# A change to a kernel

A Trainium2 kernel in Tile for eight cores. Each change is traced through the code before it is run; then its result is given, and at the end why.

## The inputs

From the reference program:

~~~python
D_MODEL = 2048
BATCH = 1
SEQ = 512
DEPTH = 1
CHUNK = 64
Q_BLOCK = 2 * CHUNK
MIX_WIDTH = D_MODEL
ATTN_WIDTH = MIX_WIDTH // 2
ATTN_HEADS = 8
ATTN_HEAD_DIM = ATTN_WIDTH // ATTN_HEADS
LRU_WIDTH = MIX_WIDTH - ATTN_WIDTH
LRU_BLOCKS = 8
LRU_BLOCK_DIM = LRU_WIDTH // LRU_BLOCKS
CONV_WIDTH = 4
LRU_C = 8.0
OFF_Q = 0
OFF_K = OFF_Q + ATTN_WIDTH
OFF_V = OFF_K + ATTN_WIDTH
OFF_F = OFF_V + ATTN_WIDTH
OFF_LX = OFF_F + ATTN_HEADS
OFF_LY = OFF_LX + LRU_WIDTH
IN_COLS = OFF_LY + LRU_WIDTH
PEER_HEADS = 8
PEER_N_KEYS = 128
PEER_N_EXPERTS = PEER_N_KEYS * PEER_N_KEYS
PEER_QUERY_DIM = 256
PEER_HALF = PEER_QUERY_DIM // 2
PEER_TOPK = 16
PEER_TOKEN_BLOCK = 128
N_ADA = 6
EPS = 1e-6
kernel_name = 'hymba_fox_rglru_peer_adaln'
_drawn_inputs = setup_float32
def setup_float32(seed: int = 0) -> dict:
    key = jax.random.key(0)
    ks = jax.random.split(key, 26)
    f32 = jnp.float32
    L, D = DEPTH, D_MODEL
    def nrm(k, shape, scale):
        return jax.random.normal(k, shape, f32) * scale
    a0 = jax.random.uniform(ks[12], (L, LRU_WIDTH), f32, 0.9, 0.999) ** (1.0 / LRU_C)
    return {
        'x': nrm(ks[0], (BATCH, SEQ, D), 1.0),
        'c': nrm(ks[1], (BATCH, D), 1.0),
        'w_ada': nrm(ks[2], (L, D, N_ADA * D), 0.5 * D ** -0.5),
        'b_ada': nrm(ks[3], (L, N_ADA * D), 0.01),
        'g_mix': 1.0 + nrm(ks[4], (L, D), 0.05),
        'w_in': nrm(ks[5], (L, D, IN_COLS), D ** -0.5),
        'b_f': jax.random.uniform(ks[6], (L, ATTN_HEADS), f32, 1.0, 4.0),
        'conv_w': nrm(ks[7], (L, CONV_WIDTH, LRU_WIDTH), CONV_WIDTH ** -0.5),
        'conv_b': nrm(ks[8], (L, LRU_WIDTH), 0.01),
        'lru_w_a': nrm(ks[9], (L, LRU_BLOCKS, LRU_BLOCK_DIM, LRU_BLOCK_DIM), LRU_BLOCK_DIM ** -0.5),
        'lru_b_a': nrm(ks[10], (L, LRU_WIDTH), 0.01),
        'lru_w_x': nrm(ks[11], (L, LRU_BLOCKS, LRU_BLOCK_DIM, LRU_BLOCK_DIM), LRU_BLOCK_DIM ** -0.5),
        'lru_b_x': nrm(ks[13], (L, LRU_WIDTH), 0.01),
        'lru_lambda': jnp.log(a0) - jnp.log1p(-a0),
        'g_attn_out': 1.0 + nrm(ks[14], (L, ATTN_WIDTH), 0.05),
        'g_lru_out': 1.0 + nrm(ks[15], (L, LRU_WIDTH), 0.05),
        'w_out': nrm(ks[16], (L, MIX_WIDTH, D), MIX_WIDTH ** -0.5),
        'g_ffn': 1.0 + nrm(ks[17], (L, D), 0.05),
        'peer_w_q': nrm(ks[18], (L, D, PEER_HEADS * PEER_QUERY_DIM), D ** -0.5),
        'peer_k1': nrm(ks[19], (L, PEER_HEADS, PEER_N_KEYS, PEER_HALF), PEER_HALF ** -0.5),
        'peer_k2': nrm(ks[20], (L, PEER_HEADS, PEER_N_KEYS, PEER_HALF), PEER_HALF ** -0.5),
        'peer_u': nrm(ks[21], (L, PEER_N_EXPERTS, D), D ** -0.5),
        'peer_v': nrm(ks[22], (L, PEER_N_EXPERTS, D), 1.0),
        'g_final': 1.0 + nrm(ks[23], (D,), 0.05),
    }
def setup_float32(seed=0):
    import zlib
    import numpy as np
    out = dict(_drawn_inputs(seed))
    spreads = {}
    factors = {'conv_b': 3.893,
     'lru_b_a': 39.652,
     'lru_b_x': 8.0,
     'g_attn_out': 2.847,
     'g_lru_out': 2.672}
    for name, (base, spread) in spreads.items():
        noise = np.random.default_rng([zlib.crc32(name.encode()), seed]).standard_normal(out[name].shape)
        drawn = base * np.exp(spread * noise) if base else spread * noise
        out[name] = __import__('jax').numpy.asarray(drawn.astype(out[name].dtype))
    for name, factor in factors.items():
        out[name] = (out[name] * factor).astype(out[name].dtype)
    return out
def setup_inputs():
    return {k: jnp.asarray(v).astype(jnp.bfloat16) for k, v in setup_float32(0).items()}
~~~

## The kernel

This version passes the check below. Parts that the changes do not touch are left out, as marked.

~~~python
import numpy as np
import concourse.bass as bass
import concourse.tile as tile
from concourse import mybir
F32 = mybir.dt.float32
BF = mybir.dt.bfloat16
U32 = mybir.dt.uint32
ALU = mybir.AluOpType
ACT = mybir.ActivationFunctionType
AX = mybir.AxisListType
GROUPS = [list(range(8))]
A8 = ("core_a", "core_b", "hbm")
EPS = 1e-6
NEG = -1.0e30
def input_shard_spec():
    return {
        "conv_w": (None, None, A8),
        "conv_b": (None, A8),
        "lru_w_a": (None, A8, None, None),
        "lru_b_a": (None, A8),
        "lru_w_x": (None, A8, None, None),
        "lru_b_x": (None, A8),
# ... lines 23 to 32 left out
def _consts():
    p = np.arange(128)
    ident = np.eye(128, dtype=np.float32)
    ones = np.ones((128, 128), np.float32)
    mask = np.where(p[None, :] <= p[:, None], 0.0, NEG).astype(np.float32)
    bs = (p[:, None] % 32 == p[None, :] % 32).astype(np.float32)
    return np.concatenate([ident, ones, mask, bs], 1)
def _consts_bf():
    import ml_dtypes
    p = np.arange(128)
    ident = np.eye(128)
    iota = np.tile(p[None, :], (128, 1)).astype(np.float64)
    m = np.arange(32)
    sela = (p[:, None] % 16 == m[None, :]).astype(np.float64)
    ones = np.ones((128, 32))
    tri = p[:, None] <= p[None, :]
    return np.concatenate([ident, iota, sela, ones, tri, np.ones((128, 128))], 1).astype(ml_dtypes.bfloat16)
def _band():
    import ml_dtypes
    x = np.arange(960)
    return (x[:, None] - 448 == np.arange(64)[None, :]).astype(ml_dtypes.bfloat16)
def kernel(tc, ins, outs):
    nc = tc.nc
    x, c, w_ada, b_ada = ins["x"], ins["c"], ins["w_ada"], ins["b_ada"]
    out = outs[0]
    V, S, G, P = nc.vector, nc.scalar, nc.gpsimd, nc.tensor
# ... lines 59 to 63 left out
    with ExitStack() as es:
# ... lines 65 to 72 left out
        def bank(shape=(128, 512), dt=F32):
            t = ps.tile(list(shape), dt, tag="b", name="pb")
            return t
        def blkt(shape, dt=BF):
            return blk.tile(shape, dt, tag="blk", name="blk")
        cf = cp.tile([128, 512], F32, name="cf")
        cb = cp.tile([128, 576], BF, name="cb")
        c_r = cp.tile([16, 128], BF, name="c_r")
# ... lines 81 to 83 left out
        maskf, bsf = cf[:, 256:384], cf[:, 384:512]
        identb, iotab, sela = cb[:, 0:128], cb[:, 128:256], cb[:, 256:288]
        onesb, trib, allb = cb[:, 288:320], cb[:, 320:448], cb[:, 448:576]
        wada_v = w_ada[0, :, :].rearrange("(k p) (j d) -> p k j d", p=128, j=6)
        def load_ada(j):
            t0 = blkt([128, 8, 256])
            t1 = blkt([128, 8, 256])
            for h, t in ((0, t0), (1, t1)):
                nc.sync.dma_start(out=t[:], in_=wada_v[:, 8 * h:8 * h + 8, j, bass.ds(pid * 256, 256)])
            return t0, t1
        def load_x(i):
            t = blkt([128, 2048])
            nc.sync.dma_start(out=t[:], in_=x[0, 128 * i:128 * i + 128, :])
            xt.append(t)
# ... lines 98 to 102 left out
        brow = cp.tile([1, 6, 256], BF, name="brow")
        nc.sync.dma_start(
            out=brow[:],
            in_=b_ada[0:1, :].rearrange("o (j d) -> o j d", j=6)[:, :, bass.ds(pid * 256, 256)])
        gmixr = cp.tile([1, 256], BF, name="gmixr")
# ... lines 108 to 111 left out
        win = big.tile([128, 16, 641], BF, name="win", tag="S1")
        w_in = ins["w_in"][0, :, :].rearrange("(k p) n -> p k n", p=128)
        def load_win(o, d, n):
            nc.sync.dma_start(out=win[:, :, d:d + n], in_=w_in[:, :, bass.ds(pid * n + o, n)])
        load_win(3080, 256, 128)
        def colload(name, src, n=1):
            t = cp.tile([128, n], BF, name=name + "_b")
            with nc.allow_non_contiguous_dma("small"):
                nc.sync.dma_start(out=t[:], in_=src)
            f = cp.tile([128, n], F32, name=name)
            G.tensor_copy(f[:], t[:])
            return f
        def vec(n):
            return ins[n][0, :].rearrange("(p o) -> p o", o=1)
        lam = colload("lam", vec("lru_lambda"))
        cw = colload("cw", ins["conv_w"][0, :, :].rearrange("i c -> c i"), 4)
# ... lines 128 to 130 left out
        lwa = cp.tile([128, 128], BF, name="lwa")
        nc.sync.dma_start(out=lwa[:], in_=ins["lru_w_a"][0, 0, :, :])
        lwx = cp.tile([128, 128], BF, name="lwx")
# ... lines 134 to 138 left out
        bf8 = cp.tile([1, 1], BF, name="bf8")
        nc.sync.dma_start(out=bf8[:], in_=ins["b_f"][0:1, bass.ds(pid, 1)])
        bf8f = cp.tile([1, 1], F32, name="bf8f")
        G.tensor_copy(bf8f[:], bf8[:])
        load_win(0, 0, 128)
        load_win(1024, 128, 128)
        gat = colload("gat", vec("g_attn_out"))
        glr = colload("glr", vec("g_lru_out"))
        R = big.tile([128, 6, 2048], BF, name="R")
        uT = {}
        PEU = (0, 5, 13, 14, 15)
        def load_u(e):
            if e >= 16:
                return
            src = ins["peer_u"][0, 128 * e:128 * e + 128, :]
            if e in PEU:
                nc.sync.dma_start(out=R[:, e % 4, :], in_=src)
                return
            for a in range(4):
                nc.sync.dma_start(out=R[32 * a:32 * a + 32, e % 4, :].rearrange("p (g f) -> p g f", g=4),
                                  in_=src[:, 512 * a:512 * a + 512].rearrange("(g i) f -> i g f", g=4))
        def transpose_u(e, engines="AA"):
            ur = R[:, e % 4, :]
            ut = blkt([128, 16, 128])
            uT[e] = ut
            if e in PEU:
                S.copy(ut[:].rearrange("p m (r j) -> p m r j", r=8), ur.rearrange("p (r m j) -> p m r j", r=8, m=16))
                for h in range(2):
                    pb = bank([128, 1024], BF)
                    for k in range(8):
                        P.transpose(pb[:, 128 * k:128 * k + 128], ut[:, 8 * h + k, :], identb)
                    (V.tensor_copy if engines[h] == "V" else S.copy)(ut[:, 8 * h:8 * h + 8, :].rearrange("p k e -> p (k e)"), pb[:])
                load_u(e + 4)
        fills = [(e, g) for e in range(16) if e not in PEU for g in range(4)]
        def fill(n):
            for _ in range(n):
                e, g = fills.pop(0)
                if g == 0:
                    transpose_u(e)
                V.transpose(uT[e][:, :, 32 * g:32 * g + 32],
                            R[:, e % 4, 512 * g:512 * g + 512].rearrange("p (r m j) -> p m r j", r=2, m=16))
                if g == 3:
                    load_u(e + 4)
        gffnr = cp.tile([1, 256], BF, name="gffnr")
        nc.sync.dma_start(out=gffnr[:], in_=ins["g_ffn"][0:1, bass.ds(pid * 256, 256)])
        for j in (2, 4, 3, 5):
            ada[j] = load_ada(j)
        wo = [blkt([128, 8, 256]) for _ in range(2)]
        for h in range(2):
            nc.sync.dma_start(out=wo[h][:], in_=ins["w_out"][0, :, :].rearrange("(k p) n -> p k n", p=128)[:, 8 * h:8 * h + 8, :])
        for e in range(4):
            load_u(e)
        xs = big.tile([128, 4, 256], BF, name="xs")
# ... lines 192 to 196 left out
        kks = cp.tile([128, 2, 128], BF, name="kks")
        nc.sync.dma_start(out=kks[:, 0, :], in_=ins["peer_k1"][0, 0, :, :])
        nc.sync.dma_start(out=kks[:, 1, :], in_=ins["peer_k2"][0, 0, :, :])
        selt = cp.tile([128, 4, 64], BF, name="selt")
        nc.sync.dma_start(out=selt[:], in_=band_d[bass.ds(448 - pid * 64, 512), :].rearrange("(i p) t -> p i t", p=128))
        gfr = cp.tile([128, 512], BF, name="gfr")
        for q in range(4):
            nc.sync.dma_start(out=gfr[32 * q:32 * q + 32, :], in_=ins["g_final"][512 * q:512 * q + 512].rearrange("(o f) -> o f", o=1).to_broadcast([32, 512]))
        ms = tc.manual_schedule(engines={mybir.EngineType.PE, mybir.EngineType.Activation, mybir.EngineType.DVE})
        ms.__enter__()
        eps_c = cp.tile([128, 1], F32, name="eps_c")
        V.memset(eps_c[:], EPS)
        def rsqrt_mean(dst, src, n):
            S.activation(dst, src, ACT.Ln, scale=1.0 / n, bias=eps_c[:])
            S.activation(dst, dst, ACT.Exp, scale=-0.5)
        def hilo(src, w, name):
            t = wk.tile([128, 2, w], BF, name=name)
            V.tensor_copy(t[:, 0, :], src)
            V.tensor_sub(t[:, 1, :], src, t[:, 0, :])
            return t
        def spread(out, hl, i, rhs, start=True, stop=True):
            for b in range(2):
                P.matmul(out, lhsT=hl[:, b, i:i + 1].to_broadcast([128, 128]), rhs=rhs,
                         start=start and b == 0, stop=stop and b == 1)
        def allgather(dst, src, pat="R p f -> S p R f"):
            with tc.collective(replica_groups=GROUPS, shared_outs=[dst], sems=1) as cc:
                (rc,) = cc.sems
                inc = cc.remote_dma_broadcast_einops(dst, src, remote_sem=rc, repeat=pat)
                cc.wait_inc(rc, inc, acquire=[dst])
        def alltoall(dst, src, pat):
            with tc.collective(replica_groups=GROUPS, shared_outs=[dst], sems=1) as cc:
                (rc,) = cc.sems
                inc = cc.remote_dma_broadcast_einops(dst, src, remote_sem=rc, rearrange=pat)
                cc.wait_inc(rc, inc, acquire=[dst])
        pc0 = bank([128, 16], BF)
        P.transpose(pc0[:], c_r[:], identb[0:16, 0:16])
        scf = cp.tile([128, 16], F32, name="scf")
        sct = cp.tile([128, 16], F32, name="sct")
        scb = cp.tile([128, 16], BF, name="scb")
        V.tensor_copy(scf[:], pc0[:])
        S.activation(sct[:], scf[:], ACT.Tanh, scale=0.5)
        V.tensor_scalar(sct[:], sct[:], 1.0, 0.5, ALU.add, ALU.mult)
        V.tensor_mul(scb[:], sct[:], scf[:])
        S.preload_act_table_set("natural_log_exp_and_others")
        def mod_mm(j):
            pm = bank([1, 256])
            for k in range(16):
                P.matmul(pm[:], lhsT=scb[:, k:k + 1], rhs=ada[j][k // 8][:, k % 8, :], start=(k == 0), stop=(k == 15))
            return pm
        def mod_scale(dst, pm, j, g):
            r = wk.tile([1, 256], F32, name="modrow")
            V.tensor_tensor(r[:], pm[:], brow[:, j, :], ALU.add)
            V.scalar_tensor_tensor(dst, r[:], 1.0, g, ALU.add, ALU.mult)
        def to_cols(g, j, name):
            pb = bank([128, 2, 8])
            for h in range(2):
                P.matmul(pb[:, h, :], lhsT=g[:, 256 * j + 128 * h:256 * j + 128 * h + 128], rhs=identf[0:8, 0:8],
                         start=True, stop=True)
            t = cp.tile([128, 16], F32, name=name)
            V.tensor_copy(t[:].rearrange("p (r h) -> p h r", h=2), pb[:])
            return t
        m1 = cp.tile([1, 512], F32, name="m1")
        mod_scale(m1[:, 0:256], mod_mm(1), 1, gmixr[:])
        pm0 = mod_mm(0)
        V.tensor_tensor(m1[:, 256:512], pm0[:], brow[:, 0, :], ALU.add)
        g1 = cp.tile([8, 512], F32, name="g1")
        allgather(g1[:], m1[:], "R p f -> S (R p) f")
        ssx = cp.tile([128, 4], F32, name="ssx")
        rsx = cp.tile([128, 4], F32, name="rsx")
        htt = big.tile([128, 16, 512], BF, name="htt", tag="S2")
        ht = [htt[:, k, :] for k in range(16)]
        def x_stat(i):
            junk = big.tile([128, 2048], BF, name="junk", tag="S3")
            r = rsx[:, i:i + 1]
            S.activation(junk[:], xt[i][:], ACT.Square, accum_out=ssx[:, i:i + 1])
            rsqrt_mean(r, ssx[:, i:i + 1], 2048)
            V.tensor_scalar(xt[i][:], xt[i][:], r, None, ALU.mult)
        def x_tr(i, engines):
            for h in range(2):
                pb = bank([128, 8, 128], BF)
                for k in range(8):
                    P.transpose(pb[:, k, :], xt[i][:, 1024 * h + 128 * k:1024 * h + 128 * k + 128], identb)
                (V.tensor_copy if engines[h] == "V" else S.copy)(htt[:, 8 * h:8 * h + 8, 128 * i:128 * i + 128], pb[:])
        x_stat(0)
        x_stat(1)
# ... lines 282 to 294 left out
        sp = cp.tile([128, 4], F32, name="sp")
# ... lines 296 to 302 left out
        hb = cp.tile([128, 2], F32, name="hb")
        V.tensor_scalar(hb[:, 0:1], lba[:], 0.5, None, ALU.mult)
        V.tensor_scalar(hb[:, 1:2], lbx[:], 0.5, None, ALU.mult)
        def proj(d):
            pb = bank()
            for k in range(16):
                P.matmul(pb[:], lhsT=win[:, k, d:d + 128], rhs=ht[k], start=(k == 0), stop=(k == 15))
            return pb
        def ftile(name):
            return tf.tile([128, 512], F32, name=name, tag="f")
        def htile(name):
            return th.tile([128, 512], BF, name=name, tag="h")
        msg = big.tile([128, 2, 520], BF, name="msg")
# ... lines 316 to 344 left out
        bfc = cp.tile([128, 1], F32, name="bfc")
        V.tensor_copy(bfc[:], bfb[:])
        vn = th.tile([128, 4, 128], BF, name="vn", tag="h")
        fc = wk.tile([128, 4], F32, name="fc", bufs=1)
        for i in range(4):
            pb = bank([128, 129])
            for k in range(16):
                P.matmul(pb[:], lhsT=htt[:, k, 128 * i:128 * i + 128], rhs=win[:, k, 512:641], start=(k == 0), stop=(k == 15))
            S.copy(vn[:, i, :], pb[:, 0:128])
            V.tensor_scalar(fc[:, i:i + 1], pb[:, 128:129], bfc[:], None, ALU.add)
        fa = wk.tile([128, 4], F32, name="fa", bufs=1)
        S.activation(fa[:], fc[:], ACT.Abs)
        S.activation(fa[:], fa[:], ACT.Exp, scale=-1.0)
        S.activation(fa[:], fa[:], ACT.Ln, bias=1.0)
        fm = wk.tile([128, 4], F32, name="fm", bufs=1)
        V.tensor_scalar(fm[:], fc[:], 0.0, None, ALU.min)
        nlf = wk.tile([128, 4], F32, name="nlf", bufs=1)
        V.tensor_sub(nlf[:], fa[:], fm[:])
        nls = wk.tile([128, 3], F32, name="nls", bufs=1)
# ... lines 364 to 367 left out
        nsh = hilo(nls[:], 3, "nsh")
        V.scalar_tensor_tensor(tz[:], tz[:], 0.5, thi[:], ALU.mult, ALU.mult)
        hh = ftile("hh")
        V.tensor_tensor_scan(hh[:], aa[:], tz[:], 0.0, ALU.mult, ALU.add)
        V.tensor_mul(hh[:], hh[:], gl[:])
        sql = htile("sql")
        V.tensor_scalar(msg[:, :, 256:512], hh[:].rearrange("p (u t) -> p u t", u=2), glr[:], None, ALU.mult)
        qT, kT = htile("qT"), htile("kT")
        pq = proj(0)
# ... lines 377 to 383 left out
        pk = proj(128)
        S.copy(kT[:], pk[:])
        ncum, ncd = ftile("ncum"), ftile("ncd")
        S.copy(ncum[:], pcum[:])
        for i in range(4):
            V.tensor_add(ncd[:, 128 * i:128 * i + 128], pcum[:, 128 * i:128 * i + 128], maskf)
        PT = [htile(f"PT{j}") for j in range(4)]
# ... lines 391 to 397 left out
        def softmax_a(i):
            n = 128 * (i + 1)
            pb = pl[i]
            lg = ftile("lg")
            if i:
                V.tensor_add(lg[:, 0:n - 128], pb[:, 0:n - 128], ncum[:, 0:n - 128])
            V.tensor_add(lg[:, n - 128:n], pb[:, n - 128:n], ncd[:, n - 128:n])
            mx = wk.tile([128, 4], F32, name="mx", bufs=4)
            V.reduce_max(mx[:, 0:1], lg[:, 0:n], axis=AX.X)
            V.tensor_scalar(mx[:, 1:2], mx[:, 0:1], -1.0, None, ALU.mult)
            pr = ftile("pr")
            S.activation(pr[:, 0:n], lg[:, 0:n], ACT.Exp, bias=mx[:, 1:2], accum_out=mx[:, 2:3])
            return pr, mx
        def softmax_b(i, pr, mx):
            n = 128 * (i + 1)
            V.reciprocal(mx[:, 3:4], mx[:, 2:3])
            p = htile("prb")
            V.tensor_scalar(p[:, 0:n], pr[:, 0:n], mx[:, 3:4], None, ALU.mult)
            pt = bank([128, 512], BF)
            for j in range(i + 1):
                P.transpose(pt[:, 128 * j:128 * j + 128], p[:, 128 * j:128 * j + 128], identb)
            for j in range(i + 1):
                S.copy(PT[j][:, 128 * i:128 * i + 128], pt[:, 128 * j:128 * j + 128])
        mga = cp.tile([1, 768], F32, name="mga")
        mrg = big.tile([128, 2, 8, 520], BF, name="mrg", tag="S3")
        def merge(u):
            po = bank([128, 256])
            for i in (2 * u, 2 * u + 1):
                for j in range(i + 1):
                    P.matmul(po[:, 128 * (i % 2):128 * (i % 2) + 128], lhsT=vn[:, j, :], rhs=PT[j][:, 128 * i:128 * i + 128],
                             start=(j == 0), stop=(j == i))
            V.tensor_scalar(msg[:, u, 0:256], po[:], gat[:], None, ALU.mult)
            sqa = th.tile([128, 256], BF, name="sqa", tag="h")
            S.activation(sqa[:], po[:], ACT.Square)
            pst = bank([128, 4])
            for i in range(2):
                P.matmul(pst[:, 2 + i:3 + i], lhsT=sql[:, 256 * u + 128 * i:256 * u + 128 * i + 128], rhs=onesb[:, 0:1], start=True, stop=True)
            for i in range(2):
                P.matmul(pst[:, i:i + 1], lhsT=sqa[:, 128 * i:128 * i + 128], rhs=onesb[:, 0:1], start=True, stop=True)
            V.tensor_copy(msg[:, u, 512:516], pst[:])
            V.tensor_sub(msg[:, u, 516:520], pst[:], msg[:, u, 512:516])
            allgather(mrg[:, u], msg[:, u])
        m2 = cp.tile([1, 256], F32, name="m2")
        gcol = cp.tile([128, 6], F32, name="gcol")
        s0 = softmax_a(0)
        s1 = softmax_a(1)
        pm2 = mod_mm(2)
        softmax_b(0, *s0)
        softmax_b(1, *s1)
        merge(0)
        s2 = softmax_a(2)
        s3 = softmax_a(3)
        transpose_u(0, "VA")
        pm4 = mod_mm(4)
        softmax_b(2, *s2)
        V.tensor_tensor(mga[:, 0:256], pm2[:], brow[:, 2, :], ALU.add)
        softmax_b(3, *s3)
        mod_scale(mga[:, 256:512], pm4, 4, gffnr[:])
        merge(1)
        xsT = big.tile([128, 2, 512], BF, name="xsT")
        for h in range(2):
            pb = bank([128, 512], BF)
            for i in range(4):
                P.transpose(pb[:, 128 * i:128 * i + 128], xs[:, i, 128 * h:128 * h + 128], identb)
            S.copy(xsT[:, h, :], pb[:])
        es2.close()
        wk = es.enter_context(tc.sbuf_pool(name="wk2", bufs=2, reuse_waits="tile"))
        mid = big.tile([128, 10, 512], F32, name="mid", tag="S1")
        msg2 = big.tile([128, 2, 2, 258], BF, name="msg2")
        mst = wk.tile([128, 2, 4], BF, name="mst", bufs=1)
        zst = wk.tile([128, 2, 8, 4], BF, name="zst", bufs=1)
        x1n = big.tile([128, 4, 256], BF, name="x1n")
        sqx = wk.tile([128, 2, 512], BF, name="sqx", bufs=1)
        zr = big.tile([128, 2, 16, 258], BF, name="zr", tag="S2")
        g2 = cp.tile([8, 256], F32, name="g2")
        def halves(ap):
            return ap.rearrange("p (a t) -> p a t", a=2)
        def wout_stats(u):
            st = wk.tile([128, 4], F32, name="st")
            V.tensor_reduce(st[:], mrg[:, u, :, 512:520].rearrange("p r (t s) -> p s r t", t=2), axis=AX.XY, op=ALU.add)
            rsm = wk.tile([128, 4], F32, name="rsm")
            rsqrt_mean(rsm[:], st[:], 1024)
            return hilo(rsm[:], 4, "rsh")
        def wout_mm(u, h):
            pp = bank([128, 2, 256])
            for a in range(2):
                for r in range(8):
                    P.matmul(pp[:, a, :], lhsT=wo[a][:, r, 128 * h:128 * h + 128], rhs=mrg[:, u, r, 256 * a:256 * a + 256],
                             start=(r == 0), stop=(r == 7))
            return pp
        def wout_scale(u, rsh):
            pb = bank([128, 4, 128])
            for i in range(4):
                spread(pb[:, i, :], rsh, i, identb)
            S.copy(mid[:, 2 + u, :], pb[:].rearrange("p a t -> p (a t)"))
        def wout_post(u, h, pp):
            rsb = halves(mid[:, 2 + u, :])
            x1T = halves(mid[:, u, :])
            t = halves(mid[:, 4 + h, :])
            V.scalar_tensor_tensor(t, pp[:], gcol[:, h:h + 1], rsb, ALU.mult, ALU.mult)
            V.tensor_add(t[:, 0, :], t[:, 0, :], xsT[:, h, 256 * u:256 * u + 256])
            V.tensor_add(x1T[:, h, :], t[:, 0, :], t[:, 1, :])
            S.activation(sqx[:, h, 256 * u:256 * u + 256], x1T[:, h, :], ACT.Square)
            V.tensor_scalar(msg2[:, u, h, 0:256], x1T[:, h, :], gcol[:, 2 + h:3 + h], None, ALU.mult)
        def wout_sums(u):
            ps2 = bank([128, 2])
            for i in range(2):
                for h in range(2):
                    P.matmul(ps2[:, i:i + 1], lhsT=sqx[:, h, 256 * u + 128 * i:256 * u + 128 * i + 128], rhs=onesb[:, 0:1],
                             start=(h == 0), stop=(h == 1))
            V.tensor_copy(mst[:, u, 0:2], ps2[:])
            V.tensor_sub(mst[:, u, 2:4], ps2[:], mst[:, u, 0:2])
        def wout_tail(u, post):
            n = 257 if u == 0 else 256
            with tc.collective(replica_groups=GROUPS, shared_outs=[zst[:, u], zr[:, u]], sems=2) as cc:
                ra, rb = cc.sems
                inc = 0
                for h in range(2):
                    if h:
                        post()
                        wout_sums(u)
                        ia = cc.remote_dma_broadcast_einops(zst[:, u], mst[:, u], remote_sem=ra, repeat="R p f -> S p R f")
                    for a in range(8):
                        inc += cc.remote_dma_broadcast_einops(zr[:, u, 8 * h + a, 0:n], msg2[16 * a:16 * a + 16, u, h, 0:n],
                                                              remote_sem=rb, repeat="R p f -> S (R p) f")
                cc.wait_inc(ra, ia, acquire=[zst[:, u]])
                cc.wait_inc(rb, inc, acquire=[zr[:, u]])
        def mod_cols(a, b):
            pgc = bank([128, 6])
            for j in range(a, b):
                P.matmul(pgc[:, j:j + 1], lhsT=mga[:, 128 * j:128 * j + 128], rhs=onesf[0:1, 0:1], start=True, stop=True)
            V.tensor_copy(gcol[:, a:b], pgc[:, a:b])
        rsh0 = wout_stats(0)
        ppa = wout_mm(0, 0)
        mod_cols(0, 4)
        wout_scale(0, rsh0)
        pm3 = mod_mm(3)
        ppb = wout_mm(0, 1)
        fill(4)
        V.tensor_tensor(mga[:, 512:768], pm3[:], brow[:, 3, :], ALU.add)
        mod_cols(4, 6)
        V.tensor_copy(msg2[:, 0, :, 256:257], gcol[:, 4:6].unsqueeze(2))
        wout_post(0, 0, ppa)
        wout_tail(0, lambda: wout_post(0, 1, ppb))
        rsh1 = wout_stats(1)
        ppa = wout_mm(1, 0)
        wout_scale(1, rsh1)
        ppb = wout_mm(1, 1)
        fill(4)
        wout_post(1, 0, ppa)
        pm5 = mod_mm(5)
        wout_tail(1, lambda: wout_post(1, 1, ppb))
        kkT = cp.tile([128, 2, 128], BF, name="kkT")
        pkk = bank([128, 2, 128], BF)
        for h in range(2):
            P.transpose(pkk[:, h, :], kks[:, h, :], identb)
        S.copy(kkT[:], pkk[:])
        gbias = cp.tile([128, 16], F32, name="gbias")
        qbias = cp.tile([128, 2], F32, name="qbias")
        rs2b = wk.tile([128, 2, 256], BF, name="rs2b", bufs=1)
        def x1_rows(u):
            for i in range(2):
                pb = bank([128, 256])
                for h in range(2):
                    P.transpose(pb[:, 128 * h:128 * h + 128], mid[:, u, 256 * h + 128 * i:256 * h + 128 * i + 128], identf)
                S.copy(x1n[:, 2 * u + i, :], pb[:])
        def h2v(k, u):
            return zr[:, u, k, 0:257 if u == 0 else 256]
        qq = wk.tile([128, 2, 512], BF, name="qq", bufs=1)
        scs = []
        def h2_stats(u):
            st2 = wk.tile([128, 2], F32, name="st2")
            V.tensor_reduce(st2[:], zst[:, u].rearrange("p r (t s) -> p s r t", t=2), axis=AX.XY, op=ALU.add)
            rs2 = wk.tile([128, 2], F32, name="rs2")
            rsqrt_mean(rs2[:], st2[:], 2048)
            return rs2
        def h2_hilo(rs2):
            return hilo(rs2[:], 2, "rs2h")
        def h2_scale(u, rs2h):
            prs = bank([128, 256])
            for i in range(2):
                spread(prs[:, 128 * i:128 * i + 128], rs2h, i, identb)
            S.copy(rs2b[:, u, :], prs[:])
        def h2_apply(u):
            for g in range(4):
                zg = zr[:, u, 4 * g:4 * g + 4, 0:256]
                V.tensor_tensor(zg, zg, rs2b[:, u, :].unsqueeze(1).to_broadcast([128, 4, 256]), ALU.mult)
        def queries_mm(u, hook=None):
            n = 257 - u
            pq = [bank([128, n]) for _ in range(2)]
            for k in range(16):
                for h in range(2):
                    P.matmul(pq[h][:], lhsT=wq[k // 8][:, k % 8, 128 * h:128 * h + 128], rhs=h2v(k, u), start=(k == 0), stop=(k == 15))
                if k == 9 and hook:
                    hook()
            return pq
        def queries_out(u, pq):
            for h in range(2):
                if u == 0:
                    V.tensor_copy(qbias[:, h:h + 1], pq[h][:, 256:257])
                V.tensor_scalar(qq[:, h, 256 * u:256 * u + 256], pq[h][:, 0:256], qbias[:, h:h + 1], None, ALU.add)
        def keys(u):
            for i in (2 * u, 2 * u + 1):
                pb = bank([128, 2, 128])
                for h in range(2):
                    P.matmul(pb[:, h, :], lhsT=qq[:, h, 128 * i:128 * i + 128], rhs=kkT[:, h, :], start=True, stop=True)
                sc = wk.tile([128, 2, 128], F32, name="sc", bufs=4)
                S.copy(sc[:], pb[:])
                scs.append(sc)
        gta = big.tile([128, 16, 512], BF, name="gta", tag="S3")
        def score_mm(e, u):
            pb = bank([128, 257 - u])
            for k in range(16):
                P.matmul(pb[:], lhsT=uT[e][:, k, :], rhs=h2v(k, u), start=(k == 0), stop=(k == 15))
            return pb
        def score_act(e, u, pb):
            if u == 0:
                S.copy(gbias[:, e:e + 1], pb[:, 256:257])
            S.activation(gta[:, e, 256 * u:256 * u + 256], pb[:, 0:256], ACT.Gelu_apprx_tanh, bias=gbias[:, e:e + 1])
        def score(e, u):
            score_act(e, u, score_mm(e, u))
        iotai = iotab[:, 0:16]
        v16 = wk.tile([128, 4, 2, 16], F32, name="v16", bufs=1)
        i16 = wk.tile([128, 4, 2, 16], U32, name="i16", bufs=1)
        vs = wk.tile([128, 4, 16], F32, name="vs", bufs=1)
        ic = wk.tile([128, 4, 16], U32, name="ic", bufs=1)
        info = wk.tile([128, 3, 64], BF, name="info", bufs=1)
        nms = wk.tile([128, 4, 4], F32, name="nms", bufs=1)
        def topk(i):
            sc = scs[i]
            for h in range(2):
                tm = wk.tile([128, 128], F32, name="tm", bufs=1)
                V.max(v16[:, i, h, 0:8], sc[:, h, :])
                V.max_index(i16[:, i, h, 0:8], v16[:, i, h, 0:8], sc[:, h, :])
                V.match_replace(tm[:], v16[:, i, h, 0:8], sc[:, h, :], -3.0e38)
                V.max(v16[:, i, h, 8:16], tm[:])
                V.max_index(i16[:, i, h, 8:16], v16[:, i, h, 8:16], tm[:])
            cd = wk.tile([128, 16, 16], F32, name="cd", bufs=1)
            V.tensor_tensor(cd[:], v16[:, i, 0, :].unsqueeze(2).to_broadcast([128, 16, 16]),
                            v16[:, i, 1, :].unsqueeze(1).to_broadcast([128, 16, 16]), ALU.add)
            cdf = cd[:].rearrange("p a b -> p (a b)")
            tc2 = wk.tile([128, 256], F32, name="tc2", bufs=1)
            V.max(vs[:, i, 0:8], cdf)
            V.max_index(ic[:, i, 0:8], vs[:, i, 0:8], cdf)
            V.match_replace(tc2[:], vs[:, i, 0:8], cdf, -3.0e38)
            V.max(vs[:, i, 8:16], tc2[:])
            V.max_index(ic[:, i, 8:16], vs[:, i, 8:16], tc2[:])
            V.tensor_scalar(nms[:, i, 0:1], vs[:, i, 0:1], -1.0, None, ALU.mult)
            ifl = wk.tile([128, 2, 16], BF, name="ifl")
            V.tensor_copy(ifl[:], i16[:, i])
            au = wk.tile([128, 2, 16], U32, name="au")
            V.tensor_scalar(au[:, 0, :], ic[:, i, :], 4, None, ALU.logical_shift_right)
            V.tensor_scalar(au[:, 1, :], ic[:, i, :], 15, None, ALU.bitwise_and)
            af = wk.tile([128, 2, 16], BF, name="af")
            V.tensor_copy(af[:], au[:])
            oh = wk.tile([128, 2, 16, 16], BF, name="oh")
            for h in range(2):
                for k8 in range(2):
                    V.tensor_tensor(oh[:, h, :, 8 * k8:8 * k8 + 8], iotae[:, 0:16, :],
                                    af[:, h, 8 * k8:8 * k8 + 8].unsqueeze(1).to_broadcast([128, 16, 8]), ALU.is_equal)
            (G if i in (1, 2) else V).tensor_tensor(oh[:], oh[:], ifl[:].unsqueeze(3).to_broadcast([128, 2, 16, 16]), ALU.mult)
            sf = wk.tile([128, 2, 16], F32, name="sf")
            V.tensor_reduce(sf[:], oh[:].rearrange("p h a k -> p h k a"), axis=AX.X, op=ALU.add)
            V.tensor_copy(info[:, 0:2, 16 * i:16 * i + 16], sf[:])
        def topk_softmax():
            ew = wk.tile([128, 4, 16], F32, name="ew", bufs=1)
            for i in range(4):
                S.activation(ew[:, i, :], vs[:, i, :], ACT.Exp, bias=nms[:, i, 0:1], accum_out=nms[:, i, 1:2])
            V.reciprocal(nms[:, :, 2:3], nms[:, :, 1:2])
            V.tensor_tensor(info[:, 2, :].rearrange("p (i k) -> p i k", i=4), ew[:], nms[:, :, 2:3].to_broadcast([128, 4, 16]), ALU.mult)
        iotae = wk.tile([128, 128, 8], BF, name="iotae", bufs=1)
        x1r = wk.tile([128, 4, 256], BF, name="x1r", bufs=1)
        r0 = h2_stats(0)
        fill(1)
        r0 = h2_hilo(r0)
        h2_scale(0, r0)
        V.tensor_tensor(m2[:], pm5[:], brow[:, 5, :], ALU.add)
        fill(1)
        h2_apply(0)
        r1 = h2_stats(1)
        fill(1)
        r1 = h2_hilo(r1)
        pq0 = queries_mm(0, lambda: h2_scale(1, r1))
        fill(1)
        h2_apply(1)
        queries_out(0, pq0)
        pb0 = score_mm(0, 0)
        keys(0)
        pq1 = queries_mm(1)
        queries_out(1, pq1)
        score_act(0, 0, pb0)
        score(0, 1)
        keys(1)
        fill(2)
        V.tensor_copy(iotae[:], iotab.unsqueeze(2).to_broadcast([128, 128, 8]))
        topk(0)
        fill(2)
        x1_rows(0)
        x1_rows(1)
        with tc.collective(replica_groups=GROUPS, shared_outs=[x1r[:], g2[:]], sems=2) as cc:
            ra, rg = cc.sems
            ia = cc.remote_dma_broadcast_einops(x1r[:].rearrange("p i f -> p (i f)"), x1n[:].rearrange("p i f -> p (i f)"),
                                                remote_sem=ra, rearrange="R (S p) f -> S (R p) f")
# ... lines 701 to 703 left out
        W1 = big.tile([128, 10240], BF, name="W1", tag="S1")
# ... lines 705 to 708 left out
        ga2h = cp.tile([8, 256], BF, name="ga2h")
        G.tensor_copy(ga2h[:], g2[:])
        ga2b = big.tile([128, 2048], BF, name="ga2b")
        def ga2_bcast():
            for q in range(4):
                pb = bank()
                for h in range(2):
                    P.matmul(pb[:, 256 * h:256 * h + 256], lhsT=identb[0:8, 2 * q + h:2 * q + h + 1].to_broadcast([8, 128]), rhs=ga2h[:], start=True, stop=True)
                S.copy(ga2b[:, 512 * q:512 * q + 512], pb[:])
        inr = big.tile([128, 8, 192], BF, name="inr")
        def send_info():
            allgather(inr[:], info[:].rearrange("p a b -> p (a b)"))
        tT = []
        wsend = W1[:, 0:8192].rearrange("p (i t) -> p i t", t=64)
        inq = big.tile([128, 12, 8, 16], BF, name="inq")
        def own_tokens():
            V.tensor_copy(inq[:], inr[:].rearrange("p r (a k) -> p a r k", k=16))
            for a in range(3):
                pb = bank([128, 64])
                for i in range(4):
                    P.matmul(pb[:], lhsT=inq[:, 4 * a + i, :, :].rearrange("p r k -> p (r k)"), rhs=selt[:, i, :],
                             start=(i == 0), stop=(i == 3))
                t = wk.tile([128, 64], BF, name=f"tT{a}", bufs=1)
                V.tensor_copy(t[:], pb[:])
                tT.append(t)
        def weights(t8):
            o2 = wk.tile([128, 128, 8], BF, name="o2", bufs=2)
            o1 = wk.tile([128, 128, 8], BF, name="o1", bufs=2)
            tb = [tT[a][:, 8 * t8:8 * t8 + 8].unsqueeze(1).to_broadcast([128, 128, 8]) for a in range(3)]
            V.tensor_tensor(o1[:], iotae[:], tb[0], ALU.is_equal)
            V.tensor_tensor(o2[:], iotae[:], tb[1], ALU.is_equal)
            V.tensor_tensor(o2[:], o2[:], tb[2], ALU.mult)
            for g in range(2):
                pb = bank([128, 4, 128])
                for u in range(4):
                    P.matmul(pb[:, u, :], lhsT=o2[:, :, 4 * g + u], rhs=o1[:, :, 4 * g + u], start=True, stop=True)
                t4 = 2 * t8 + g
                S.copy(wsend[:, :, 4 * t4:4 * t4 + 4], pb[:].rearrange("p t i -> p i t"))
        if True:
            for e in range(1, 16):
                if e == 1:
                    transpose_u(5)
                    topk(1)
                    fill(4)
                if e == 2:
                    topk(2)
                    fill(4)
                if e == 4:
                    topk(3)
                    fill(8)
                if e == 6:
                    topk_softmax()
                    send_info()
                if e == 7:
                    fill(8)
                if e == 8:
                    own_tokens()
                    ga2_bcast()
                    fill(4)
                if e in (10, 11, 12):
                    transpose_u(e + 3)
                if 9 <= e < 13:
                    for t8 in range(2 * (e - 9), 2 * (e - 8)):
                        weights(t8)
                score(e, 0)
                score(e, 1)
        wrc = R[:, 0:4, :].rearrange("p a (b i t) -> p (a b) i t", b=2, i=16)
        alltoall(R[:, 0:4, :].rearrange("p a (b f) -> p (a b) f", b=2), wsend.rearrange("p (s i) t -> p s (i t)", s=8),
                 "R p S f -> S p R f")
        for e0, e1 in ((0, 12), (12, 16)):
            for r in range(8):
                gs = gta[:, e0:e1, 64 * r:64 * r + 64]
                V.tensor_tensor(gs, gs, wrc[:, r, e0:e1, :], ALU.mult)
        vt = []
        for e in range(16):
            if e < 13:
                t = blkt([128, 2048])[:]
            elif e < 15:
                t = R[:, e - 9, :]
            else:
                t = wk.tile([128, 2048], BF, name="v15", bufs=1)[:]
# ... lines 790 to 792 left out
        def expert_out(i, w, hook=None):
# ... lines 794 to 796 left out
            def evac(q):
                c = c0 + 512 * q
                V.tensor_mul(pcr[:, i % 2, c:c + 512], py[q][:], ga2b[:, c:c + 512])
            def mm(e, q):
                P.matmul(py[q][:], lhsT=gta[:, e, 128 * i:128 * i + 128], rhs=vt[e][:, c0 + 512 * q:c0 + 512 * q + 512],
                         start=(e == 0), stop=(e == 15))
            def send(a, b):
                alltoall(pcr[:, 2 + i % 2, a:b], pcr[:, i % 2, a:b], "R (S p) f -> S (R p) f")
            if last:
                for q in range(2):
# ... lines 807 to 811 left out
                    send(c0 + 512 * q, c0 + 512 * q + 512)
            else:
                for e in range(16):
                    for q in range(2):
# ... lines 816 to 822 left out
        def finish_a(i):
            ry = pcr[:, 2 + i % 2, :]
            pf = bank()
            for q in range(4):
                P.matmul(pf[32 * q:32 * q + 32, :], lhsT=sela, rhs=ry[:, 512 * q:512 * q + 512], start=True, stop=True,
                         tile_position=(0, 32 * q))
            xx = wk.tile([128, 512], F32, name="xx", bufs=1)
            jk = wk.tile([128, 512], BF, name="jk", bufs=1)
            fs = wk.tile([128, 4], F32, name="fs")
            for h in range(2):
                c = slice(256 * h, 256 * h + 256)
                V.tensor_add(xx[:, c], pf[:, c], x1f[:, i, c])
                S.activation(jk[:, c], xx[:, c], ACT.Square, accum_out=fs[:, h:h + 1])
            V.tensor_mul(xx[:], xx[:], gfr[:])
            fst[i] = (xx, fs)
        def finish_b(i):
# ... lines 839 to 843 left out
            fo = wk.tile([128, 512], BF, name="fo", bufs=1)
            V.tensor_scalar(fo[:, 0:320], xx[:, 0:320], fs[:, 2:3], None, ALU.mult)
            S.mul(fo[:, 320:512], xx[:, 320:512], fs[:, 2:3])
            fr = big.tile([128, 8, 512], BF, name="fr", tag="S2")
# ... lines 848 to 857 left out
        if True:
            for i in range(4):
                expert_out(i, 0)
                if i:
                    finish_a(i - 1)
                expert_out(i, 1, (lambda: finish_b(i - 1)) if i else None)
            finish_a(3)
            finish_b(3)
        ms.__exit__(None, None, None)
~~~

## The check

Each version is built for the chip and then run in the instruction-level simulator with its race detector on. The run must end, and the outputs must be finite and agree with the reference within bounds. A version can fail by a data race, a semaphore race, a deadlock, NaN or inf, wrong values, a read of memory that it has not written, or a refusal by the build. The simulator fills memory that was never written with NaN and refuses most reads of bytes that still belong to an earlier tile. Tile gives a tile its slot at its first write; tiles of one tag take their slots in the order in which the code first writes them, while other ready work may be reordered; a deadlock over slots is found when the kernel is built.

## Change 1, to the kernel above

~~~diff
--- before.py
+++ after.py
@@ -146,7 +146,7 @@
         glr = colload("glr", vec("g_lru_out"))
         R = big.tile([128, 6, 2048], BF, name="R")
         uT = {}
-        PEU = (0, 5, 13, 14, 15)
+        PEU = (1, 5, 7, 8)
         def load_u(e):
             if e >= 16:
                 return
@@ -157,25 +157,31 @@
             for a in range(4):
                 nc.sync.dma_start(out=R[32 * a:32 * a + 32, e % 4, :].rearrange("p (g f) -> p g f", g=4),
                                   in_=src[:, 512 * a:512 * a + 512].rearrange("(g i) f -> i g f", g=4))
-        def transpose_u(e, engines="AA"):
-            ur = R[:, e % 4, :]
-            ut = blkt([128, 16, 128])
-            uT[e] = ut
-            if e in PEU:
-                S.copy(ut[:].rearrange("p m (r j) -> p m r j", r=8), ur.rearrange("p (r m j) -> p m r j", r=8, m=16))
-                for h in range(2):
-                    pb = bank([128, 1024], BF)
-                    for k in range(8):
-                        P.transpose(pb[:, 128 * k:128 * k + 128], ut[:, 8 * h + k, :], identb)
-                    (V.tensor_copy if engines[h] == "V" else S.copy)(ut[:, 8 * h:8 * h + 8, :].rearrange("p k e -> p (k e)"), pb[:])
+        def block(e):
+            if e not in uT:
+                uT[e] = blkt([128, 16, 128])
+            return uT[e]
+        def permute(e, q):
+            S.copy(block(e)[:, 4 * q:4 * q + 4, :].rearrange("p m (r j) -> p m r j", r=8),
+                   R[:, e % 4, :].rearrange("p (r m j) -> p m r j", r=8, m=16)[:, 4 * q:4 * q + 4])
+            if q == 3:
                 load_u(e + 4)
+        def transpose_q(e, q):
+            pb = bank([128, 512], BF)
+            for k in range(4):
+                P.transpose(pb[:, 128 * k:128 * k + 128], uT[e][:, 4 * q + k, :], identb)
+            S.copy(uT[e][:, 4 * q:4 * q + 4, :].rearrange("p k e -> p (k e)"), pb[:])
+        def transpose_u(e):
+            for q in range(4):
+                permute(e, q)
+                if q:
+                    transpose_q(e, q - 1)
+            transpose_q(e, 3)
         fills = [(e, g) for e in range(16) if e not in PEU for g in range(4)]
         def fill(n):
             for _ in range(n):
                 e, g = fills.pop(0)
-                if g == 0:
-                    transpose_u(e)
-                V.transpose(uT[e][:, :, 32 * g:32 * g + 32],
+                V.transpose(block(e)[:, :, 32 * g:32 * g + 32],
                             R[:, e % 4, 512 * g:512 * g + 512].rearrange("p (r m j) -> p m r j", r=2, m=16))
                 if g == 3:
                     load_u(e + 4)
@@ -446,14 +452,20 @@
         softmax_b(1, *s1)
         merge(0)
         s2 = softmax_a(2)
+        permute(1, 0)
+        permute(1, 1)
         s3 = softmax_a(3)
-        transpose_u(0, "VA")
+        fill(1)
         pm4 = mod_mm(4)
+        transpose_q(1, 0)
+        transpose_q(1, 1)
+        pm3 = mod_mm(3)
         softmax_b(2, *s2)
         V.tensor_tensor(mga[:, 0:256], pm2[:], brow[:, 2, :], ALU.add)
         softmax_b(3, *s3)
         mod_scale(mga[:, 256:512], pm4, 4, gffnr[:])
         merge(1)
+        V.tensor_tensor(mga[:, 512:768], pm3[:], brow[:, 3, :], ALU.add)
         xsT = big.tile([128, 2, 512], BF, name="xsT")
         for h in range(2):
             pb = bank([128, 512], BF)
@@ -477,6 +489,8 @@
             V.tensor_reduce(st[:], mrg[:, u, :, 512:520].rearrange("p r (t s) -> p s r t", t=2), axis=AX.XY, op=ALU.add)
             rsm = wk.tile([128, 4], F32, name="rsm")
             rsqrt_mean(rsm[:], st[:], 1024)
+            return rsm
+        def wout_hilo(rsm):
             return hilo(rsm[:], 4, "rsh")
         def wout_mm(u, h):
             pp = bank([128, 2, 256])
@@ -527,23 +541,28 @@
             for j in range(a, b):
                 P.matmul(pgc[:, j:j + 1], lhsT=mga[:, 128 * j:128 * j + 128], rhs=onesf[0:1, 0:1], start=True, stop=True)
             V.tensor_copy(gcol[:, a:b], pgc[:, a:b])
-        rsh0 = wout_stats(0)
+        rs0 = wout_stats(0)
+        fill(1)
+        rsh0 = wout_hilo(rs0)
+        mod_cols(0, 6)
+        V.tensor_copy(msg2[:, 0, :, 256:257], gcol[:, 4:6].unsqueeze(2))
         ppa = wout_mm(0, 0)
-        mod_cols(0, 4)
         wout_scale(0, rsh0)
-        pm3 = mod_mm(3)
         ppb = wout_mm(0, 1)
-        fill(4)
-        V.tensor_tensor(mga[:, 512:768], pm3[:], brow[:, 3, :], ALU.add)
-        mod_cols(4, 6)
-        V.tensor_copy(msg2[:, 0, :, 256:257], gcol[:, 4:6].unsqueeze(2))
+        fill(2)
         wout_post(0, 0, ppa)
+        permute(1, 2)
+        permute(1, 3)
+        transpose_q(1, 2)
+        transpose_q(1, 3)
         wout_tail(0, lambda: wout_post(0, 1, ppb))
-        rsh1 = wout_stats(1)
+        rs1 = wout_stats(1)
+        fill(1)
+        rsh1 = wout_hilo(rs1)
         ppa = wout_mm(1, 0)
         wout_scale(1, rsh1)
         ppb = wout_mm(1, 1)
-        fill(4)
+        fill(2)
         wout_post(1, 0, ppa)
         pm5 = mod_mm(5)
         wout_tail(1, lambda: wout_post(1, 1, ppb))
@@ -623,7 +642,8 @@
         ic = wk.tile([128, 4, 16], U32, name="ic", bufs=1)
         info = wk.tile([128, 3, 64], BF, name="info", bufs=1)
         nms = wk.tile([128, 4, 4], F32, name="nms", bufs=1)
-        def topk(i):
+        ohs = {}
+        def topk_a(i):
             sc = scs[i]
             for h in range(2):
                 tm = wk.tile([128, 128], F32, name="tm", bufs=1)
@@ -655,9 +675,11 @@
                 for k8 in range(2):
                     V.tensor_tensor(oh[:, h, :, 8 * k8:8 * k8 + 8], iotae[:, 0:16, :],
                                     af[:, h, 8 * k8:8 * k8 + 8].unsqueeze(1).to_broadcast([128, 16, 8]), ALU.is_equal)
-            (G if i in (1, 2) else V).tensor_tensor(oh[:], oh[:], ifl[:].unsqueeze(3).to_broadcast([128, 2, 16, 16]), ALU.mult)
+            ohs[i] = oh
+            (G if i else V).tensor_tensor(oh[:], oh[:], ifl[:].unsqueeze(3).to_broadcast([128, 2, 16, 16]), ALU.mult)
+        def topk_b(i):
             sf = wk.tile([128, 2, 16], F32, name="sf")
-            V.tensor_reduce(sf[:], oh[:].rearrange("p h a k -> p h k a"), axis=AX.X, op=ALU.add)
+            V.tensor_reduce(sf[:], ohs[i][:].rearrange("p h a k -> p h k a"), axis=AX.X, op=ALU.add)
             V.tensor_copy(info[:, 0:2, 16 * i:16 * i + 16], sf[:])
         def topk_softmax():
             ew = wk.tile([128, 4, 16], F32, name="ew", bufs=1)
@@ -672,26 +694,23 @@
         r0 = h2_hilo(r0)
         h2_scale(0, r0)
         V.tensor_tensor(m2[:], pm5[:], brow[:, 5, :], ALU.add)
+        h2_apply(0)
         fill(1)
-        h2_apply(0)
         r1 = h2_stats(1)
         fill(1)
         r1 = h2_hilo(r1)
         pq0 = queries_mm(0, lambda: h2_scale(1, r1))
-        fill(1)
         h2_apply(1)
         queries_out(0, pq0)
         pb0 = score_mm(0, 0)
         keys(0)
+        score_act(0, 0, pb0)
         pq1 = queries_mm(1)
+        V.tensor_copy(iotae[:], iotab.unsqueeze(2).to_broadcast([128, 128, 8]))
+        fill(1)
+        topk_a(0)
         queries_out(1, pq1)
-        score_act(0, 0, pb0)
         score(0, 1)
-        keys(1)
-        fill(2)
-        V.tensor_copy(iotae[:], iotab.unsqueeze(2).to_broadcast([128, 128, 8]))
-        topk(0)
-        fill(2)
         x1_rows(0)
         x1_rows(1)
         with tc.collective(replica_groups=GROUPS, shared_outs=[x1r[:], g2[:]], sems=2) as cc:
@@ -747,29 +766,33 @@
         if True:
             for e in range(1, 16):
                 if e == 1:
-                    transpose_u(5)
-                    topk(1)
+                    topk_b(0)
+                    fill(5)
+                    topk_a(1)
+                if e == 2:
+                    keys(1)
+                    fill(1)
+                    topk_b(1)
+                    topk_a(2)
+                if e in (3, 5, 6):
+                    transpose_u({3: 5, 5: 7, 6: 8}[e])
+                if e == 4:
                     fill(4)
-                if e == 2:
-                    topk(2)
-                    fill(4)
-                if e == 4:
-                    topk(3)
-                    fill(8)
-                if e == 6:
+                    topk_b(2)
+                    topk_a(3)
+                    fill(1)
+                    topk_b(3)
                     topk_softmax()
                     send_info()
-                if e == 7:
-                    fill(8)
-                if e == 8:
+                if e == 6:
+                    fill(7)
+                if e == 9:
                     own_tokens()
                     ga2_bcast()
-                    fill(4)
-                if e in (10, 11, 12):
-                    transpose_u(e + 3)
-                if 9 <= e < 13:
-                    for t8 in range(2 * (e - 9), 2 * (e - 8)):
+                if 10 <= e < 14:
+                    for t8 in range(2 * (e - 10), 2 * (e - 9)):
                         weights(t8)
+                    fill(min(4, len(fills)))
                 score(e, 0)
                 score(e, 1)
         wrc = R[:, 0:4, :].rearrange("p a (b i t) -> p (a b) i t", b=2, i=16)
@@ -828,6 +851,8 @@
                          tile_position=(0, 32 * q))
             xx = wk.tile([128, 512], F32, name="xx", bufs=1)
             jk = wk.tile([128, 512], BF, name="jk", bufs=1)
+            if i == 0:
+                S.preload_act_table_set("natural_log_exp_and_others")
             fs = wk.tile([128, 4], F32, name="fs")
             for h in range(2):
                 c = slice(256 * h, 256 * h + 256)
~~~

### Trace

1. The hunks in order:
 - `PEU` becomes (1, 5, 7, 8).
 - `transpose_u` is split into `block`, `permute` and `transpose_q` (tag "blk", banks [128, 512] BF, rows of `R`). `fill` now calls `block(e)`.
 - Attention tail: `permute(1, 0/1)`, `fill(1)`, `transpose_q(1, 0/1)`, an earlier `pm3`, and the `mga[:, 512:768]` add moved up.
 - `wout_stats` returns `rsm`, and `wout_hilo` is split off.
 - W_out section: `mod_cols(0, 6)`, smaller fills, the rest of block 1.
 - `topk` becomes `topk_a`/`topk_b` with `ohs`. GpSimd multiplies for i = 1, 2, 3.
 - Query section: fills moved or removed, `iotae` earlier, `keys(1)` later.
 - Expert loop: new schedule of fills, `transpose_u`, `topk` and `weights`.
 - `finish_a` preloads a table set at i == 0.

2. Block tiles. `permute(e, q)` copies `R` row `e % 4` into m = 4q..4q+3 of the block, and `transpose_q(e, q)` transposes those four [128, 128] pieces and copies them back to the same place. Over q = 0..3 that covers 16 pieces, so a PEU block is complete. The bank holds 512 bf16, or 1024 B, within 2 KiB. Inside `transpose_u`, `permute(q)` comes before `transpose_q(q)` for each q, and q = 3 closes after the loop. Block 1 gets q = 0, 1 in the attention tail and q = 2, 3 before `wout_tail(0)`. Complete before `score(1, ...)`.

3. Is an `R` row overwritten or read before its load? Rows are e % 4, with loads 0 to 3 up front.
 - `permute(1, 3)` emits `load_u(5)`.
 - Fill (0, 3) emits `load_u(4)` and (2, 3) emits `load_u(6)`.
 - (3, 3) emits `load_u(7)` and (4, 3) emits `load_u(8)`.
 - `transpose_u(5)` at e = 3 emits `load_u(9)`, ahead of (9, 0) at e = 4.
 - `transpose_u(7)` at e = 5 emits `load_u(11)`, and `transpose_u(8)` at e = 6 emits `load_u(12)`.
Each load follows the last reader of its row in the code, and Tile orders that dependency.

4. The moved modulation. `pm3 = mod_mm(3)` is read by `V.tensor_tensor(mga[:, 512:768], pm3[:], ...)` after `merge(1)`. `mod_cols(0, 6)` then reads all six 128-column pieces of `mga`: 0:256 from `pm2`, 256:512 from `mod_scale`, 512:768 from `pm3`. All are written earlier. `gcol[:, 4:6]` is thus ready for the `msg2` column copy.

5. Could the banks lock up with `pm2`, `pm4` and `pm3` open? The first release is the `mga[:, 0:256]` add, which on Vector follows only the reciprocal and scale of `softmax_b(2)`. Neither of those reads `pm3`, so even if PE had to stall for a bank at `mod_mm(3)`, the add does not need that matmul. The pool's buffer count is on a left-out line, but no printed line forms a cycle.

6. The topk split. `topk_a(0)` and `topk_a(1)` use `scs[0]` and `scs[1]` from `keys(0)`. `keys(1)` at e == 2 comes before `topk_a(2)`, and its input `qq` comes from `queries_out(1, pq1)` before the loop. `iotae` is written before `topk_a(0)`. Each `topk_b(i)` comes before `topk_a(i + 2)`, so two `oh` slots suffice. All four `info` pieces exist before `send_info`. GpSimd's multiply at i = 3 has SBUF operands only. In order.

7. Now the fill budget. `fills` has 16 − 4 = 12 blocks with four pieces each: 48 entries, in the order 0, 2, 3, 4, 6, 9, 10, 11, 12, 13, 14, 15. As a test of the method on the previous version: 11 blocks give 44, and its printed calls are 4+4, then 1+1+1+1, 2+2, then 4, 4, 8, 8, 4 in the loop, exactly 44. So no left-out line can hold a fill, since a further `fills.pop(0)` would have met an empty list there.

8. The new calls before the loop:
 - Attention tail: 1, giving (0, 0).
 - W_out: 1, 2, 1, 2, giving (0, 1) to (0, 3) and (2, 0) to (2, 2). Running total 7.
 - After `h2_stats(0)`: 1, (2, 3). After `h2_apply(0)`: 1, (3, 0). After `h2_stats(1)`: 1, (3, 1). Total 10.
 - Before `topk_a(0)`: 1, (3, 2). Total 11.
The `fill(1)` after `queries_mm(0, ...)` and both `fill(2)` are removed.

9. In the loop:
 - e = 1: `fill(5)` gives (3, 3) and (4, 0..3). Total 16.
 - e = 2: `fill(1)` gives (6, 0). Total 17.
 - e = 4: `fill(4)` and `fill(1)` give (6, 1..3), (9, 0), (9, 1). Total 22.
 - e = 6: `fill(7)` gives (9, 2), (9, 3), (10, 0..3), (11, 0). Total 29.
 - e = 10: `fill(min(4, len(fills)))` sits outside the `t8` loop, so it runs once: (11, 1..3), (12, 0). Total 33.
 - e = 11: (12, 1..3), (13, 0). Total 37.
 - e = 12: (13, 1..3), (14, 0). Total 41.
 - e = 13: (14, 1..3), (15, 0). Total 45.
 - e = 14 and 15: the guard `10 <= e < 14` is false, so no fill.
Entries (15, 1), (15, 2), (15, 3) remain in the list and are never popped.

10. Does anything else write block 15? `transpose_u` is called only for 5, 7 and 8, and `permute` otherwise only for 1. In the previous version 15 was in `PEU` and `transpose_u(15)` wrote it at e = 12; that call is gone. Blocks 9 to 14 are each complete by the trip that scores them. For block 15 only `V.transpose(block(e)[:, :, 0:32], ...)` ran.

11. At e = 15, `score_mm` reads `lhsT=uT[e][:, k, :]`, all 128 columns for each k. `uT[15]` exists because (15, 0) created it, so no Python key error hides this. Columns 32..127 of every k are bytes of a "blk" slot that this tile never wrote. They belong to an earlier tile if the slot was reused, as a tag shared by so many loads makes likely, or are NaN if fresh. The check refuses the first case as a stale read. No later line fills them before `score(15, 0)`.

12. The late `weights` shift covers t8 = 0..7 at e = 10..13, after `own_tokens` at e = 9, so `wsend` is whole. The table preload in `finish_a(0)` writes no tensor; the rest of the finish path is partly left out.

13. Weighing: every other hunk traced holds on the printed lines, with slot counts for "blk" and the banks unseen. The fill shortage is arithmetic and occurs on every schedule: 45 of 48 pieces are transposed, and the last expert block is read three quarters unwritten. The forecast is a read of memory never written or still another tile's, at `score(15, 0)`.

Verdict before the run: it reads memory that it has not written, or goes out of bounds (chance of passing: 3 in 100).

### Result

The version read memory that it had not written, or went out of bounds.

~~~text
concourse.bass_interp.WorkerFailure: Worker process crashed during simulation: 1 (exit code 1), 2 (exit code 1), 3 (exit code 1), 4 (exit code 1), 5 (exit code 1), 6 (exit code 1), 7 (exit code 1), 8 (exit code 1)
Worker 1 raised RuntimeError: Attempt to read data for sbuf tensor blk_2309 (id: 238) accessed memory that's potentially conflicting with
- blk_1035 (line 77, id: 139)
(The other workers' errors are in this exception's `raised`, and on stderr.)
~~~

## Trying a fix

Step 9 found this, and step 11 its read: `blk_2309` (id 238) fits `uT[15]`, and `blk_1035` (id 139), made in `blkt`, is the slot's earlier tile. The guard ends the fills at e = 13, at 45 of 48; the last three must precede `score(15, 0)`.

~~~diff
--- before.py
+++ after.py
@@ -793,4 +793,5 @@
                     for t8 in range(2 * (e - 10), 2 * (e - 9)):
                         weights(t8)
+                if e >= 10:
                     fill(min(4, len(fills)))
                 score(e, 0)
~~~

The trip e = 14 now pops (15, 1), (15, 2) and (15, 3), giving 48, and e = 15 pops none. Row 3 was loaded for block 15 after (11, 3) at e = 10. No new tile is allocated, and the first-write order of the tag stays the same, so slots should hold. The risk left is a fault after `score(15, 0)` that the crash hid, such as in the finish path. Chance of passing: 90 in 100.

The patched version passed the check.

The run confirms that the three missing pieces were the fault: the patch cures it, adding only the `fill` at e = 14 and a call at e = 15 that pops none. It gives up no part of the change; Vector has three more transposes after `weights` is finished. That `blk_2309` is `uT[15]` remains an inference from the count. The patched version was not run on a chip.

## Why change 1 failed

The rule comes from the code: every block not in `PEU` needs four `fill` entries before `score` reads it. Before the change, block 15 was in `PEU` and `transpose_u(15)` wrote all of it at e = 12, outside the list, while 44 pops emptied the 44 entries.

On a chip (not run) the code settles harm: the scores of expert block 15 would be computed from stale bytes.

The trace in hindsight. Steps 7 to 11 decided it, and they hold. Step 11 left open whether the slot was fresh or reused; the message settles that it was reused. Step 5 left the bank count open, since it is on a left-out line; that the build finished and the patched version passed with the same attention tail closes that doubt, and the check reported no second fault.

To carry over. When a change alters which blocks are fed by a shared work list, add up every pop against the list's new length, and check that each block, the last included, is complete before its first read; a `min(..., len(...))` bound guards against popping too much, and nothing in it reports entries left over.
